# Order of the small input loads on the SP queue at the start of the convolution and sampled-attention stage

A Trainium2 kernel in raw Bass, reviewed for correctness before it was run.

## The reference

~~~python
import jax, jax.numpy as jnp
from jax import lax
import numpy as np
D_MODEL = 1024
BATCH = 1
SEQ = 1024
DEPTH = 2
DEC_BATCH = 8
DEC_SEQ = 8
PAST_LEN = 8192
PAGE_SIZE = 128
N_MIXERS = 2
N_ATT_LAYERS = (DEPTH + 1) // 2
N_DN_LAYERS = DEPTH // 2
EPS = 1e-6
N_HEADS = 8
HEAD_DIM = D_MODEL // N_HEADS
N_KV_HEADS = 2
GROUP = N_HEADS // N_KV_HEADS
ATT_WIDTH = N_HEADS * HEAD_DIM
IDX_HEADS = 8
IDX_DIM = 64
TOPK_MAX = 256
Q_BLOCK = 128
ATT_SIZES = (ATT_WIDTH, N_KV_HEADS * HEAD_DIM, N_KV_HEADS * HEAD_DIM, IDX_HEADS * IDX_DIM, IDX_DIM, IDX_HEADS, ATT_WIDTH)
ATT_IN = 2 * ATT_WIDTH + 2 * N_KV_HEADS * HEAD_DIM + IDX_HEADS * IDX_DIM + IDX_DIM + IDX_HEADS
DN_HEADS = 8
DN_DK = 128
DN_DV = 128
DN_WIDTH = DN_HEADS * DN_DV
CONV_W = 4
CONV_DIM = 2 * DN_HEADS * DN_DK + DN_WIDTH
CHUNK = 64
DN_IN = CONV_DIM + DN_WIDTH + 2 * DN_HEADS
kernel_name = 'dsa_gated_deltanet_hybrid_step'
def _rms_norm(x, gain):
    xf = x.astype(jnp.float32)
    y = xf * lax.rsqrt(jnp.mean(xf * xf, axis=-1, keepdims=True) + EPS)
    return (y * gain.astype(jnp.float32)).astype(x.dtype)
def _l2norm(x):
    xf = x.astype(jnp.float32)
    return xf * lax.rsqrt(jnp.sum(xf * xf, axis=-1, keepdims=True) + EPS)
def _split(p, sizes):
    offs, acc = [], 0
    for s in sizes[:-1]:
        acc += s
        offs.append(acc)
    return jnp.split(p, offs, axis=-1)
def _gather_rows(rows, idx):
    return jax.vmap(lambda r, i: r[i])(rows, idx)
def _gated_out(o, gate, w_out):
    return (o * jax.nn.silu(gate)) @ w_out
def _att_project(xn, w_in, q_gain, k_gain, ik_gain):
    B, T, _ = xn.shape
    q, k, v, iq, ik, iw, gate = _split(xn @ w_in, ATT_SIZES)
    q = _rms_norm(q.reshape(B, T, N_HEADS, HEAD_DIM), q_gain) * (HEAD_DIM ** -0.5)
    k = _rms_norm(k.reshape(B, T, N_KV_HEADS, HEAD_DIM), k_gain)
    v = v.reshape(B, T, N_KV_HEADS, HEAD_DIM)
    iq = iq.reshape(B, T, IDX_HEADS, IDX_DIM)
    ik = _rms_norm(ik, ik_gain)
    iw = iw * (IDX_HEADS ** -0.5 * IDX_DIM ** -0.5)
    return q, k, v, iq, ik, iw, gate
def _indexer_topk(iq, iw, ik, q_pos, topk):
    L = ik.shape[1]
    s = jnp.einsum('bthd,bld->bthl', iq.astype(jnp.float32), ik.astype(jnp.float32))
    score = jnp.einsum('bth,bthl->btl', iw.astype(jnp.float32), jax.nn.relu(s))
    admissible = jnp.arange(L)[None, None, :] <= q_pos[None, :, None]
    score = jnp.where(admissible, score, -jnp.inf)
    _, idx = lax.top_k(score, topk)
    return idx, idx <= q_pos[None, :, None]
def _sparse_attend(q, k_sel, v_sel, valid):
    B, T = q.shape[:2]
    qg = q.reshape(B, T, N_KV_HEADS, GROUP, HEAD_DIM).astype(jnp.float32)
    logits = jnp.einsum('btgrd,btkgd->btgrk', qg, k_sel.astype(jnp.float32))
    logits = jnp.where(valid[:, :, None, None, :], logits, -jnp.inf)
    p = jax.nn.softmax(logits, axis=-1)
    o = jnp.einsum('btgrk,btkgd->btgrd', p, v_sel.astype(jnp.float32))
    return o.reshape(B, T, ATT_WIDTH).astype(q.dtype)
def _att_prompt(q, k, v, iq, iw, ik):
    B, S = q.shape[:2]
    nb = S // Q_BLOCK
    topk = min(TOPK_MAX, S // 4)
    def to_blocks(a):
        return jnp.swapaxes(a.reshape(B, nb, Q_BLOCK, *a.shape[2:]), 0, 1)
    def block(args):
        qb, iqb, iwb, pos = args
        idx, valid = _indexer_topk(iqb, iwb, ik, pos, topk)
        return _sparse_attend(qb, _gather_rows(k, idx), _gather_rows(v, idx), valid)
    pos = jnp.arange(S).reshape(nb, Q_BLOCK)
    out = lax.map(block, (to_blocks(q), to_blocks(iq), to_blocks(iw), pos))
    return jnp.swapaxes(out, 0, 1).reshape(B, S, ATT_WIDTH)
def _att_sample(q, k, v, iq, iw, ik, cache_k, cache_v, cache_idx_k, page_table, layer):
    B, T = q.shape[:2]
    past = page_table.shape[1] * PAGE_SIZE
    ik_past = cache_idx_k[page_table][..., layer, :].reshape(B, past, IDX_DIM)
    ik_all = jnp.concatenate([ik_past.astype(ik.dtype), ik], axis=1)
    q_pos = past + jnp.arange(T)
    idx, valid = _indexer_topk(iq, iw, ik_all, q_pos, min(TOPK_MAX, (past + T) // 4))
    in_past = idx < past
    pidx = jnp.minimum(idx, past - 1)
    phys = jax.vmap(lambda pt, pg: pt[pg])(page_table, pidx // PAGE_SIZE)
    off = pidx % PAGE_SIZE
    nidx = jnp.clip(idx - past, 0, T - 1)
    def select(cache, new):
        old = cache[phys, off][:, :, :, layer]
        return jnp.where(in_past[..., None, None], old.astype(new.dtype), _gather_rows(new, nidx))
    return _sparse_attend(q, select(cache_k, k), select(cache_v, v), valid)
def _short_conv(x, buf, w):
    T = x.shape[1]
    xp = jnp.concatenate([buf.astype(x.dtype), x], axis=1)
    y = sum(xp[:, i:i + T] * w[i] for i in range(CONV_W))
    return jax.nn.silu(y), xp[:, T:]
def _gated_delta_chunked(q, k, v, g, beta, S0):
    B, T, H, _ = q.shape
    n = -(-T // CHUNK)
    pad = n * CHUNK - T
    def blocks(a):
        a = jnp.pad(a, [(0, 0), (0, pad)] + [(0, 0)] * (a.ndim - 2))
        return a.reshape(B, n, CHUNK, H, -1).transpose(1, 0, 3, 2, 4)
    qc, kc, vc = blocks(q), blocks(k), blocks(v)
    gc, bc = blocks(g[..., None])[..., 0], blocks(beta[..., None])[..., 0]
    incl = jnp.tril(jnp.ones((CHUNK, CHUNK), bool))
    strict = jnp.tril(jnp.ones((CHUNK, CHUNK), bool), k=-1)
    eye = jnp.eye(CHUNK, dtype=jnp.float32)
    def step(S, inp):
        qb, kb, vb, gb, bb = inp
        gcum = jnp.cumsum(gb, axis=-1)
        diff = gcum[..., :, None] - gcum[..., None, :]
        decay = jnp.exp(jnp.where(incl, diff, -jnp.inf))
        kk = jnp.einsum('bhid,bhjd->bhij', kb, kb)
        a_mat = bb[..., :, None] * kk * jnp.where(strict, decay, 0.0)
        rhs = bb[..., None] * (vb - jnp.exp(gcum)[..., None] * jnp.einsum('bhcd,bhdv->bhcv', kb, S))
        u = lax.linalg.triangular_solve(eye + a_mat, rhs, left_side=True, lower=True, unit_diagonal=True)
        qk = jnp.einsum('bhid,bhjd->bhij', qb, kb) * decay
        o = jnp.exp(gcum)[..., None] * jnp.einsum('bhcd,bhdv->bhcv', qb, S) + jnp.einsum('bhij,bhjv->bhiv', qk, u)
        glast = gcum[..., -1]
        S_new = jnp.exp(glast)[..., None, None] * S + jnp.einsum(
            'bhcd,bhcv->bhdv', kb * jnp.exp(glast[..., None] - gcum)[..., None], u)
        return S_new, o
    S_fin, o = lax.scan(step, S0, (qc, kc, vc, gc, bc))
    o = o.transpose(1, 0, 3, 2, 4).reshape(B, n * CHUNK, H, -1)[:, :T]
    return o, S_fin
def _dn_branch(xn, S0, conv_buf, w_in, conv_w, A_log, dt_bias, o_gain, w_out):
    B, T, _ = xn.shape
    qkv, z, b, a = _split(xn @ w_in, (CONV_DIM, DN_WIDTH, DN_HEADS, DN_HEADS))
    qkv, new_buf = _short_conv(qkv, conv_buf, conv_w)
    q, k, v = _split(qkv, (DN_HEADS * DN_DK, DN_HEADS * DN_DK, DN_WIDTH))
    q = _l2norm(q.reshape(B, T, DN_HEADS, DN_DK)) * (DN_DK ** -0.5)
    k = _l2norm(k.reshape(B, T, DN_HEADS, DN_DK))
    v = v.reshape(B, T, DN_HEADS, DN_DV).astype(jnp.float32)
    beta = jax.nn.sigmoid(b.astype(jnp.float32))
    g = -jnp.exp(A_log.astype(jnp.float32)) * jax.nn.softplus(a.astype(jnp.float32) + dt_bias.astype(jnp.float32))
    o, S_new = _gated_delta_chunked(q, k, v, g, beta, S0.astype(jnp.float32))
    o = _rms_norm(o, o_gain).astype(xn.dtype).reshape(B, T, DN_WIDTH)
    return _gated_out(o, z, w_out), S_new.astype(S0.dtype), new_buf
def setup_inputs(seed: int = 0) -> dict:
    key = jax.random.key(seed)
    ks = jax.random.split(key, 24)
    n_pages = PAST_LEN // PAGE_SIZE
    n_pool = (5 * DEC_BATCH * n_pages) // 4
    def nrm(k, shape, scale=1.0):
        return scale * jax.random.normal(k, shape, jnp.float32)
    page_table = jax.random.permutation(ks[7], n_pool)[: DEC_BATCH * n_pages].reshape(DEC_BATCH, n_pages).astype(jnp.int32)
    dt = jnp.exp(jax.random.uniform(ks[20], (N_DN_LAYERS, DN_HEADS), jnp.float32, np.log(1e-3), np.log(1e-1)))
    return {
        'x_prompt': nrm(ks[0], (BATCH, SEQ, D_MODEL)),
        'x_sample': nrm(ks[1], (DEC_BATCH, DEC_SEQ, D_MODEL)),
        'cache_k': nrm(ks[2], (n_pool, PAGE_SIZE, N_ATT_LAYERS, N_KV_HEADS, HEAD_DIM)),
        'cache_v': nrm(ks[3], (n_pool, PAGE_SIZE, N_ATT_LAYERS, N_KV_HEADS, HEAD_DIM)),
        'cache_idx_k': nrm(ks[4], (n_pool, PAGE_SIZE, N_ATT_LAYERS, IDX_DIM)),
        'state_dn_S': nrm(ks[5], (DEC_BATCH, N_DN_LAYERS, DN_HEADS, DN_DK, DN_DV), 0.1),
        'state_dn_conv': nrm(ks[6], (DEC_BATCH, N_DN_LAYERS, CONV_W - 1, CONV_DIM)),
        'page_table': page_table,
        'att_norm': 1.0 + nrm(ks[8], (N_ATT_LAYERS, D_MODEL), 0.05),
        'att_w_in': nrm(ks[9], (N_ATT_LAYERS, D_MODEL, ATT_IN), D_MODEL ** -0.5),
        'att_q_gain': 1.0 + nrm(ks[10], (N_ATT_LAYERS, HEAD_DIM), 0.05),
        'att_k_gain': 1.0 + nrm(ks[11], (N_ATT_LAYERS, HEAD_DIM), 0.05),
        'att_ik_gain': 1.0 + nrm(ks[12], (N_ATT_LAYERS, IDX_DIM), 0.05),
        'att_w_out': nrm(ks[13], (N_ATT_LAYERS, ATT_WIDTH, D_MODEL), ATT_WIDTH ** -0.5),
        'dn_norm': 1.0 + nrm(ks[14], (N_DN_LAYERS, D_MODEL), 0.05),
        'dn_w_in': nrm(ks[15], (N_DN_LAYERS, D_MODEL, DN_IN), D_MODEL ** -0.5),
        'dn_conv_w': nrm(ks[16], (N_DN_LAYERS, CONV_W, CONV_DIM), CONV_W ** -0.5),
        'dn_A_log': jnp.log(jax.random.uniform(ks[17], (N_DN_LAYERS, DN_HEADS), jnp.float32, 1.0, 16.0)),
        'dn_dt_bias': dt + jnp.log(-jnp.expm1(-dt)),
        'dn_o_gain': 1.0 + nrm(ks[18], (N_DN_LAYERS, DN_DV), 0.05),
        'dn_w_out': nrm(ks[19], (N_DN_LAYERS, DN_WIDTH, D_MODEL), DN_WIDTH ** -0.5),
    }
def reference(x_prompt, x_sample, cache_k, cache_v, cache_idx_k, state_dn_S, state_dn_conv, page_table,
              att_norm, att_w_in, att_q_gain, att_k_gain, att_ik_gain, att_w_out,
              dn_norm, dn_w_in, dn_conv_w, dn_A_log, dn_dt_bias, dn_o_gain, dn_w_out):
    y_p, y_s = x_prompt, x_sample
    kp, vp, ikp, ks_, vs_, iks = [], [], [], [], [], []
    Sp, cp, Ss, cs = [], [], [], []
    for i in range(DEPTH):
        l = i // N_MIXERS
        if i % N_MIXERS == 0:
            xn = _rms_norm(y_p, att_norm[l])
            q, k, v, iq, ik, iw, gate = _att_project(xn, att_w_in[l], att_q_gain[l], att_k_gain[l], att_ik_gain[l])
            y_p = y_p + _gated_out(_att_prompt(q, k, v, iq, iw, ik), gate, att_w_out[l])
            kp.append(k); vp.append(v); ikp.append(ik)
            xn = _rms_norm(y_s, att_norm[l])
            q, k, v, iq, ik, iw, gate = _att_project(xn, att_w_in[l], att_q_gain[l], att_k_gain[l], att_ik_gain[l])
            o = _att_sample(q, k, v, iq, iw, ik, cache_k, cache_v, cache_idx_k, page_table, l)
            y_s = y_s + _gated_out(o, gate, att_w_out[l])
            ks_.append(k); vs_.append(v); iks.append(ik)
        else:
            xn = _rms_norm(y_p, dn_norm[l])
            B = xn.shape[0]
            S0 = jnp.zeros((B, DN_HEADS, DN_DK, DN_DV), xn.dtype)
            buf0 = jnp.zeros((B, CONV_W - 1, CONV_DIM), xn.dtype)
            out, S_new, buf_new = _dn_branch(xn, S0, buf0, dn_w_in[l], dn_conv_w[l], dn_A_log[l], dn_dt_bias[l], dn_o_gain[l], dn_w_out[l])
            y_p = y_p + out
            Sp.append(S_new); cp.append(buf_new)
            xn = _rms_norm(y_s, dn_norm[l])
            out, S_new, buf_new = _dn_branch(xn, state_dn_S[:, l], state_dn_conv[:, l], dn_w_in[l], dn_conv_w[l], dn_A_log[l], dn_dt_bias[l], dn_o_gain[l], dn_w_out[l])
            y_s = y_s + out
            Ss.append(S_new); cs.append(buf_new)
    k_prompt = jnp.stack(kp, axis=2)
    v_prompt = jnp.stack(vp, axis=2)
    idx_k_prompt = jnp.stack(ikp, axis=2)
    k_sample = jnp.stack(ks_, axis=2)
    v_sample = jnp.stack(vs_, axis=2)
    idx_k_sample = jnp.stack(iks, axis=2)
    dn_S_prompt = jnp.stack(Sp, axis=1)
    dn_conv_prompt = jnp.stack(cp, axis=1)
    dn_S_sample = jnp.stack(Ss, axis=1)
    dn_conv_sample = jnp.stack(cs, axis=1)
    return (y_p, y_s, k_prompt, v_prompt, idx_k_prompt, k_sample, v_sample, idx_k_sample,
            dn_S_prompt, dn_conv_prompt, dn_S_sample, dn_conv_sample)
_drawn_inputs = setup_inputs
def setup_inputs(seed=0):
    import zlib
    import numpy as np
    out = dict(_drawn_inputs(seed))
    spreads = {}
    factors = {'att_q_gain': 8.0}
    for name, (base, spread) in spreads.items():
        noise = np.random.default_rng([zlib.crc32(name.encode()), seed]).standard_normal(out[name].shape)
        drawn = base * np.exp(spread * noise) if base else spread * noise
        out[name] = __import__('jax').numpy.asarray(drawn.astype(out[name].dtype))
    for name, factor in factors.items():
        out[name] = (out[name] * factor).astype(out[name].dtype)
    return out
~~~

## The kernel before

This version passed the check below.

Parts that the change does not touch are left out, as marked.

~~~python
from contextlib import ExitStack
import numpy as np
import concourse.bass as bass
from concourse import mybir
F32 = mybir.dt.float32
I32 = mybir.dt.int32
U32 = mybir.dt.uint32
ALU = mybir.AluOpType
ACT = mybir.ActivationFunctionType
AX = mybir.AxisListType
P = 128
DM = 1024
KT = DM // P
SEQ = 1024
NT = SEQ // P + 1
ROWS = NT * P
DB, DS = 8, 8
NS = DB * DS
PAST = 8192
PAGE = 128
NPG = PAST // PAGE
POOLN = 640
H, G, HD = 8, 2, 128
GRP = H // G
IH, ID = 8, 64
TOPK = 256
EPS = 1e-6
NB = SEQ // P
FREE = TOPK // P
KM = [P * i * (i + 1) // 2 for i in range(NB + 1)]
CONV = 3072
CW_TAPS = 4
BIG = 1e30
Q0, K0, V0 = 0, 1024, 1280
IQ0, IK0, IW0, G0 = 1536, 2048, 2112, 2120
ATT_IN = 3144
GROUPS = ((2, 3), (4, 5, 6, 7))
SEARCH = [(group, k) for group in GROUPS for k in range(32 + len(group))]
TOPK_IN = {"index": (0, 3), "index_late": (3, 6), "sample_scores": (6, 40), "heads": (34 + 32, len(SEARCH))}
SIGN_FROM = 40 - 34
NX = 3 * TOPK // 8
NX_P, NX_L, NX_B = 55, 87, 90
NX_C = 0
WR = 3
KEYS, RPG = 16, 8
SEQ_ORDER = (0, 1, 4, 5, 2, 3, 6, 7)
NGI = PAST // (KEYS * P)
RING = 8
FRONT = {"tri": "c_tri", "blk": "c_blk", "m1c": "c_m1", "m2c": "c_m2", "lev": "c_lev", "bsel": "c_bsel", "i16": "c_i16", "b16": "c_b16"}
# ... lines 50 to 53 left out
def new_sem(nc, env, name):
    s = nc.alloc_semaphore(name=name)
# ... lines 56 to 164 left out
def index_project(nc, env):
    d, keep = env["dram"], env["keep"]
    NTRIO = NT // 3
    XR = 3
    NEW = DS // 2
    with ExitStack() as ctx:
        def sb(name, shape, dt=F32):
            return ctx.enter_context(nc.sbuf_tensor(name, shape, dt))
# ... lines 173 to 197 left out
        tpb = ctx.enter_context(nc.psum_tensor("tp_x", [P, 2, 4, P], F32))
        ikp = ctx.enter_context(nc.psum_tensor("ik_ps", [P, 2, 512], F32))
        kq = ctx.enter_context(nc.psum_tensor("iq_key_score", [P, 4, 512], F32))
# ... lines 201 to 217 left out
        EARLY, LATE = range(FREE, 5), range(5, NB)
        SHARE = first_duo[EARLY.stop] // 4
# ... lines 220 to 534 left out
def sample_scores(nc, env):
    d, keep = env["dram"], env["keep"]
    HALF = PAST // 2
    NEW = DS // 2
    CW = 512
    RB = 4
    with ExitStack() as ctx:
        def sb(name, shape, dt=F32):
            return ctx.enter_context(nc.sbuf_tensor(name, shape, dt))
        def sem(name):
            return new_sem(nc, env, name)
        cmn = sb("new_causal", [P, NEW])
        kTs = sb("kTs", [P, 4, CW])
        rl = sb("relu_s", [P, RB, 2, CW])
        junk = sb("junk_topk_s", [P, 18 * P])
        tps = ctx.enter_context(nc.psum_tensor("tps", [P, 2, 4, P], F32))
        sps = ctx.enter_context(nc.psum_tensor("sps", [P, 2, 2, CW], F32))
        rps = ctx.enter_context(nc.psum_tensor("rps", [P, 2, CW], F32))
# ... lines 553 to 562 left out
        NSTEP = 2 * NGI * DB
        NPAIR = NSTEP // 2
        CHUNKS = NSTEP // DB
# ... lines 566 to 575 left out
        def _(sp):
            sp.dma_start(cmn[:], d["c_new_causal"]).then_inc(loads, 16)
            wv = d["att_w_in"].rearrange("l (k p) n -> p (l k) n", p=P)
            sp.dma_start(wa[:, :, 0:512], wv[:, :, K0:K0 + 512]).then_inc(wa_in[0], 16)
# ... lines 580 to 667 left out
        def _(dve):
# ... lines 669 to 671 left out
            dve.wait_ge(red_done, NPAIR // 2 + 1)
            link(dve.tensor_tensor(scores[:, HALF:HALF + NEW], rps[:, 0, 0:NEW], cmn[:], ALU.add))
def head_project(nc, env, between):
    d, keep = env["dram"], env["keep"]
    m, NC, ACC = NT, 5, 6
    QK = (H + G) * HD
    with ExitStack() as ctx:
        def sb(name, shape, dt=F32):
            return ctx.enter_context(nc.sbuf_tensor(name, shape, dt))
# ... lines 681 to 698 left out
        tpb = ctx.enter_context(nc.psum_tensor("tpb", [P, 2, 4, P], F32))
        acc = ctx.enter_context(nc.psum_tensor("acc", [P, ACC, 512], F32))
# ... lines 701 to 709 left out
        NST = 4
        def stored(par, times):
            return 16 * (NST * times + (1 if par == 0 else 0))
        DUO = ((0, 1), (2, 2), (3, 4))
# ... lines 714 to 1030 left out
def prompt_attend(nc, env, between):
    d, keep = env["dram"], env["keep"]
    ident, kT, v_nat, key_mask, wo = (keep[k] for k in ("ident", "kT", "v_nat", "key_mask", "wo"))
    NH = NB * H
    LR = 3
    OG_AT, Y_AT = 3, 6
    PAIRS = NB // 2
    ORDER = ("11", "S2", "S1", "12", "S3", "S4", "22")
    LAST_ORDER = ("11", "12", "S2", "S1", "S3", "S4", "22")
    SQUARE_AT, NORM_AT = 3, 6
    with ExitStack() as ctx:
        def sb(name, shape, dt=F32):
            return ctx.enter_context(nc.sbuf_tensor(name, shape, dt))
# ... lines 1044 to 1059 left out
        ring = ctx.enter_context(nc.psum_tensor("ring", [P, 2, SEQ], F32))
        tpb = ctx.enter_context(nc.psum_tensor("tp_blk", [P, 2, 4, P], F32))
        ops = ctx.enter_context(nc.psum_tensor("o_blk", [P, 2, 512], F32))
# ... lines 1063 to 1083 left out
        LAST_HALF = 2 * NB - 1
# ... lines 1085 to 1499 left out
KR, EARLY_KEYS = 8, 4
# ... lines 1501 to 1511 left out
def dn_inputs(nc, env, between):
    d, keep = env["dram"], env["keep"]
    ident, xT = keep["ident"], keep["xT"]
    XR = 3
    CH = [(CONV, 512), (CONV + 512, 512), (CONV + 1024, 16)]
    with ExitStack() as ctx:
        def sb(name, shape, dt=F32):
            return ctx.enter_context(nc.sbuf_tensor(name, shape, dt))
# ... lines 1520 to 1533 left out
        acc = ctx.enter_context(nc.psum_tensor("acc_dn", [P, 6, 512], F32))
# ... lines 1535 to 1549 left out
        PAIRS, PRODUCTS = NB // 2, 7
# ... lines 1551 to 1854 left out
                dve.tensor_tensor(th[:, 1, 0:512], u2, bank(p, 0), ALU.subtract).then_inc(c21_ok, 1)
            def rounds(a, e):
                between(dve, NX_B + a, NX_B + e)
            rounds(0, 2)
            norm(2)
            inputs()
            norm(3)
            rounds(2, 3)
            sums_a(1)
            norm(4)
            rounds(3, 4)
            norm(5)
            sums_b(1)
            rounds(4, 5)
            def row_numbers():
                phys, phys2 = sel["phys"], sel["phys2"].rearrange("p (u k) -> p u k", u=2)
                link(dve.tensor_tensor(phys2[:, 0, :], phys2[:, 0, :], phys2[:, 1, :], ALU.add))
                link(dve.tensor_copy(phys, phys2[NS:, 0, :]))
                link(dve.tensor_tensor(phys, phys, phys2[0:NS, 0, :], ALU.add))
                dve.scalar_tensor_tensor(phys, phys, float(PAGE), sel["of"], ALU.mult, ALU.add).then_inc(phys_ok, 1)
            for p in range(1, PAIRS):
                part1(p)
                if p + 1 < PAIRS:
                    sums_a(p + 1)
                if p == 1:
                    norm(6)
                    norm(7)
                    rounds(5, 6)
                elif p == 2:
                    page_hits(keep, sel, dve, link, 0)
                else:
                    page_sums(keep, sel, dve, link, 1)
                    row_numbers()
                part2(p)
                out12(p)
                if p == 2:
                    page_sums(keep, sel, dve, link, 0)
                elif p == 3:
                    dve.wait_ge(row_t, 1)
                    dve.tensor_copy(keep["rowidx"][:].bitcast(U32), turned_rows).then_inc(row_ok, 1)
                out21(p)
                if p + 1 < PAIRS:
                    sums_b(p + 1)
                if p == 1:
                    merged()
                elif p == 2:
                    page_hits(keep, sel, dve, link, 1)
            n = NB - 1
            dve.wait_ge(th_ok, gated(n))
            dve.wait_ge(st[n % 2], 16 * (n // 2))
            dve.wait_ge(gz_ok, n)
            dve.tensor_tensor(gz[:, n % 2, :].rearrange("p (h e) -> p h e", h=H), th[:, n % 2, :].rearrange("p (h e) -> p h e", h=H),
                              go[:].unsqueeze(1).broadcast_to([P, H, HD]), ALU.mult).then_inc(gz_ok, 1)
            x11, x12, x22 = xT[:, half1, 0:512], xT[:, half1, 512:1024], xT[:, half2, 512:1024]
            t1, t2 = keep["w_out_s"][:, half1, :], keep["w_out_s"][:, half2, :]
            link(dve.tensor_tensor(t1, x12, x11, ALU.subtract))
            link(dve.tensor_tensor(t2, x22, t1, ALU.subtract))
def page_hits(keep, sel, dve, link, u):
    found = keep["scores"][:, 0:NPG // 4 * TOPK].rearrange("p (g k) -> p g k", k=TOPK)
    for g in range(NPG // 4):
        n = u * NPG // 4 + g
        ins = dve.tensor_scalar(found[:, g, :], sel["pg2"], float(n), sel["ptf"][:, n:n + 1], ALU.is_equal, ALU.mult)
    link(ins)
def page_sums(keep, sel, dve, link, u):
    found = keep["scores"][:, 0:NPG // 4 * TOPK].rearrange("p (g k) -> p g k", k=TOPK)
    phys2 = sel["phys2"].rearrange("p (u k) -> p u k", u=2)
    for g in (8, 4, 2):
        link(dve.tensor_tensor(found[:, 0:g, :], found[:, 0:g, :], found[:, g:2 * g, :], ALU.add))
    link(dve.tensor_tensor(phys2[:, u, :], found[:, 0, :], found[:, 1, :], ALU.add))
def conv_attend(nc, env, between):
    d, keep = env["dram"], env["keep"]
    ident, xT, kTn, cw, og = (keep[k] for k in ("ident", "xT", "kT_new", "conv_w", "og_s"))
    top_v, top_i = keep["top_v"], keep["top_i"]
    w, cw_n, ba, al, dtb = (keep[k] for k in ("w_ch", "conv_w_nat", "ba", "a_log", "dt_bias"))
    beta, g_dec = keep["beta"][:, 1:, :], keep["g"][:, 1:, :]
    NCH = CONV // P
    YR = 3
    VR, TR = 12, 8
    QT = 16
    NQT = NS // QT
    STRIPS = 4
    QUADS = NS // STRIPS
    DIAG = 32 + H
    PROBS, WEIGH, OUT, AHEAD = 4, 4, 3, 4
    NU = NS + QT + WEIGH + OUT
    PAIRS = NCH // 2
    PRODUCTS = 7
    POINTS = 4 + PRODUCTS * (PAIRS - 1)
    FIRST = 3
    LAST = POINTS - 1
    HEADS_AT, MASKS_AT = 1, 5
    GATES_AT = 2
    weight = [1 + (QT + AHEAD <= j < NS) for j in range(NU)]
    def point(j):
        return FIRST + (LAST - FIRST) * sum(weight[:j]) // sum(weight)
    point_of = [point(j) for j in range(NU)]
    def units(k):
        return [j for j in range(NU) if point_of[j] == k]
    def pair_point(i, r):
        return 4 + PRODUCTS * (i - 1) + r
    def made(i, r):
        return PRODUCTS * (i - 1) + r + 1
    with ExitStack() as ctx:
        def sb(name, shape, dt=F32):
            return ctx.enter_context(nc.sbuf_tensor(name, shape, dt))
        def sem(name):
            return new_sem(nc, env, name)
        t1 = sb("t1_g", [P, NB, H])
        t2 = sb("t2_g", [P, NB, H])
        xp = sb("x_pad", [P, 2, 3 + SEQ])
        tail = sb("tail", [P, 3, NCH])
        sums = sb("weight_sums", [P, 4, 4, P])
        y = sb("y_ch", [P, YR, SEQ])
        nb = sb("new_buf", [3 * NCH, P])
        t4 = sb("input_sum4", [P, 4, 512])
        p1, p5, u1, u2 = (sb(k, [P, 512]) for k in ("prod1", "prod5", "u1_ch", "u2_ch"))
        sel = keep["sel"]
        key = sel["key"]
        bias = sb("slot_bias", [NS, TOPK])
        seln = sb("sel_new", [NS, DS])
        selb = sb("sel_bias", [NS, 4, DS])
        eq = sb("expand_q", [NS, 4, P])
        cmn = sb("new_allowed", [P, 32])
        rowidx = keep["rowidx"][:].bitcast(U32).rearrange("p (c q) -> p c q", c=2)
        mask_s = sb("mask_s", [P, 4, TOPK])
        mask_n = sb("mask_n", [P, 4, 32])
        qs = sb("qs", [P, H, NS])
        qTq = sb("qTq", [P, NS, H])
        qpad = sb("q_padded", [P, G, STRIPS, STRIPS * DIAG])
        ppad = sb("p_padded", [P, 2, STRIPS, STRIPS * DIAG])
        kt_first = sb("keys_turned", [P, 4, 512])
        hit = kt_first[0:NS].rearrange("p r (s k) -> p (r s) k", k=TOPK)
        vg = keep["home"][:, 0:VR * 512].rearrange("p (r c e) -> p r c e", c=2, e=256)
        kt_more = keep["home"][:, VR * 512:].rearrange("p (r n) -> p r n", n=512)
        kg = keep["scores"][:, 0:KR * 512].rearrange("p (r c e) -> p r c e", c=2, e=256)
        def turned_keys(j):
            return kt_first[:, j % TR, :] if j % TR < 4 else kt_more[:, j % TR - 4, :]
        vnew = sb("vnew", [32, NQT, HD])
        gnat = keep["y_t0"][0:NS, :]
        wo = [keep["w_out_s"][:], keep["scores"][:, 0:H * 512].rearrange("p (h n) -> p h n", h=H)]
        ws = keep["home"][:].rearrange("p (a k n) -> p a k n", a=2, k=KT)
        wo_in, ws_in = ([env["stores"][f"{k}{i}"] for i in range(2)] for k in ("wo_s_in", "ws_in"))
        xs_in, ys_done = env["stores"]["xs_in"], env["stores"]["ys_done"]
        gT = [t.rearrange("p (h q) -> p h q", h=GRP) for t in (top_v[:], top_i[:].bitcast(F32))]
        lg = sb("lg", [P, TOPK + 32])
        pr = sb("pr", [P, TOPK + 32])
        mx = sb("mx", [P, 1])
        rs = sb("rs", [P, 1])
        pTn = sb("pT_new", [32, 2, P])
        o_s = sb("o_rows", [P, G * HD])
        acc, mm = keep["acc_ch"], env["mm_ch"]
        acc2 = ctx.enter_context(nc.psum_tensor("acc_ch2", [P, 512], F32))
        bank = (acc[:, 0, :], acc[:, 1, :], acc2[:])
        tpk = ctx.enter_context(nc.psum_tensor("tpk", [P, 2, 512], F32))
        lgp = ctx.enter_context(nc.psum_tensor("lgp", [P, 512], F32))
        lgt = ctx.enter_context(nc.psum_tensor("lgt", [P, 512], F32))
        op = ctx.enter_context(nc.psum_tensor("op", [P, 512], F32))
        def weights(c):
            return w[:, c % 4, :, :]
        half1, half2 = slice(0, 4), slice(4, 8)
        b11, b21, b22 = xT[:, half1, 0:512], xT[:, half2, 0:512], xT[:, half2, 512:1024]
        t1x, t2x, t3x = keep["w_out_s"][:, half1, :], keep["w_out_s"][:, half2, :], xT[:, half1, 512:1024]
        S1, S2, S3, S4 = (sums[:, k, :, :] for k in range(4))
        w_in, cw_in = env["w_ch_in"] + [sem("w_ch3_in")], env["cw_in"]
        prod, p1_ok, p5_ok, c11_ok, s12_ok, s34_ok, t_ok, u1_ok, u2_ok, c22_ok, c12_ok, c21_ok = (
            sem("st_" + s) for s in ("prod", "p1_ok", "p5_ok", "c11_ok", "s12_ok", "s34_ok", "t_ok", "u1_ok", "u2_ok", "c22_ok", "c12_ok", "c21_ok"))
        ga, gb, ach = sem("g_act"), sem("g_dve"), sem("g_chain_act")
        cw_t, zero_ok, x_ok, tail_ok, tail_t, conv_ok, silu_ok = (
            sem("ch_" + s) for s in ("cw_t", "zero_ok", "x_ok", "tail_ok", "tail_t", "conv_ok", "silu_ok"))
        st = [env["stores"][f"qkv_out{u}"] for u in range(YR)]
        dch = sem("dve_chain_ch")
        mk_in, mask_done, mask_ok = (sem("sel_" + s) for s in ("mk_in", "mask_done", "mask_ok"))
        loads = sem("sa_loads")
        k_in = env["kg_in"]
        v_in = [sem(f"vg_in{i}") for i in range(VR // STRIPS)]
        pad_ok, qTq_ok, gT_done, gT_ok, kT_done, kT_ok, dot_done, lg_done, mx_ok, ex_ok, pr_ok, pt_done, pt_ok, v_read, os_ok, ot_done, o_ok = (
            sem("sa_" + s) for s in ("pad_ok", "qTq_ok", "gT_done", "gT_ok", "kT_done", "kT_ok", "dot_done", "lg_done", "mx_ok", "ex_ok", "pr_ok", "pt_done", "pt_ok", "v_read", "os_ok", "ot_done", "o_ok"))
        block = ctx.enter_context(nc.Block())
        cv = d["cache_v"].rearrange("n j l g e -> (n j) (l g e)")
        @block.sync
        def _(sp):
            wv = d["dn_w_in"].rearrange("l (k p) n -> p (l k) n", p=P)
            def load(c):
                if 4 <= c < 6:
                    sp.wait_ge(mm, 2 * (c - 3))
                elif c >= 6:
                    sp.wait_ge(prod, made(c // 2 - 2, 6))
                    sp.wait_ge(s34_ok, c // 2 - 2)
                sp.dma_start(weights(c), wv[:, :, c * P:(c + 1) * P]).then_inc(w_in[c % 4], 16)
            load(3)
            sp.dma_start(keep["dn_gain"][:], d["dn_norm_cols"]).then_inc(env["stores"]["dg_in"], 16)
            sp.dma_start(eq[:].rearrange("p a b -> p (a b)"), d["c_expand_q"]).then_inc(mk_in, 16)
            sp.dma_start(cmn[:], d["c_new_allowed"]).then_inc(mk_in, 16)
            sp.dma_start(qs[:], d["qT_d"][0:P, :].rearrange("p (a b) -> p a b", a=H)[:, :, 0:NS]).then_inc(loads, 16)
            sp.dma_start(gnat[:], d["gate_d"][0:NS, :]).then_inc(loads, 16)
            for g in range(G):
                sp.dma_start(vnew[g * QT:(g + 1) * QT, :, :],
                             d["v_all"][0:NS, g * HD:(g + 1) * HD].rearrange("(t q) e -> q t e", t=NQT)).then_inc(loads, 16)
            def store(c):
                sp.wait_ge(silu_ok, c + 1)
                sp.dma_start(d["qkv_d"][c][:, P:], y[:, c % YR, :]).then_inc(st[c % YR], 16)
            def unit_half(ready, a, half):
                sp.wait_ge(v_read, ready)
                sp.dma_start(ws[:, a, half, :], wv[:, half, a * 512:(a + 1) * 512]).then_inc(ws_in[a], 16)
            for i in range(1, PAIRS):
                if i + 1 < PAIRS:
                    load(2 * i + 2)
                    load(2 * i + 3)
                else:
                    unit_half(QUADS - 2, 0, half2)
                    sp.wait_ge(prod, made(i, 2))
                    sp.dma_start(wo[0], d["att_w_out"].rearrange("l (h p) n -> p (l h) n", p=P)[:, :, 0:512]).then_inc(wo_in[0], 16)
                store(2 * i - 2)
                store(2 * i - 1)
                if i == PAIRS - 2:
                    sp.wait_ge(gT_done, 1)
                    sp.dma_start(keep["y_t0"][:], d["x_all"][0:P, :]).then_inc(xs_in, 16)
                    sp.wait_ge(dot_done, QUADS)
                    sp.dma_start(wo[1], d["att_w_out"].rearrange("l (h p) n -> p (l h) n", p=P)[:, :, 512:1024]).then_inc(wo_in[1], 16)
                    sp.dma_start(ws[:, 1, half2, :], wv[:, half2, 512:1024]).then_inc(ws_in[1], 16)
            unit_half(QUADS - 1, 1, half1)
            unit_half(QUADS, 0, half1)
            sp.wait_ge(prod, made(PAIRS - 1, 6))
            sp.dma_start(keep["w_more_s"], wv[:, :, 1024:1536]).then_inc(env["stores"]["ws_in2"], 16)
            store(NCH - 2)
            store(NCH - 1)
            env["new_buf"] = nb[:]
        @block.gpsimd
        def _(pool):
            pool.memset(xp[:, :, 0:CW_TAPS - 1], 0.0).then_inc(zero_ok, 1)
            def keys(j):
                if j >= KR:
                    pool.wait_ge(kT_done, j - KR + 1)
                gather_keys_of(pool, env, j)
            def values(j):
                if j >= VR:
                    pool.wait_ge(v_read, (j - VR) // STRIPS + 1)
                for c in range(2):
                    pool.indirect_dma_start(vg[:, j % VR, c, :], None, cv,
                                            bass.IndirectOffsetOnAxis(ap=rowidx[:, c, query(j):query(j) + 1], axis=0)).then_inc(v_in[j // STRIPS % (VR // STRIPS)], 16)
            for j in range(EARLY_KEYS, NS + QT + AHEAD):
                if j < NS:
                    keys(j)
                if j == EARLY_KEYS:
                    pool.memset(qpad[:], 0.0).then_inc(pad_ok, 1)
                if j == 6:
                    pool.memset(ppad[:], 0.0).then_inc(pad_ok, 1)
                if j == QT + AHEAD:
                    pool.wait_ge(mask_ok, 1)
                if j >= QT + AHEAD:
                    values(j - QT - AHEAD)
        @block.tensor
        def _(pe):
            pe.wait_ge(cw_in, 16)
            pe.transpose(lgt[:, 0:4 * NCH], cw_n[:], ident[0:4 * NCH, 0:4 * NCH]).then_inc(cw_t, 1)
            def gates():
                pe.wait_ge(loads, 64)
                for h in range(H):
                    ins = pe.transpose(tpk[:, 0, h * NS:(h + 1) * NS], gnat[:, h * HD:(h + 1) * HD], ident[0:NS, 0:NS])
                ins.then_inc(gT_done, 1)
            def mask(t):
                pe.wait_ge(mask_ok, t + 1)
                pe.matmul(lgt[:, 0:TOPK], eq[:, t, :], bias[:], start=True, stop=True)
                pe.matmul(lgt[:, TOPK:TOPK + 32], eq[:, t, :], selb[:].rearrange("p a b -> p (a b)"), start=True, stop=True).then_inc(mask_done, 1)
            def turn(j):
                pe.wait_ge(k_in[j % KR], 32 * (j // KR + 1))
                if j >= 2:
                    pe.wait_ge(kT_ok, j - 1)
                elif j == 0:
                    pe.wait_ge(gT_ok, 1)
                for g in range(G):
                    for c in range(2):
                        a = (2 * g + c) * P
                        ins = pe.transpose(tpk[:, j % 2, a:a + P], kg[:, j % KR, c, g * HD:(g + 1) * HD], ident[:])
                ins.then_inc(kT_done, 1)
            def strip(n):
                return slice(32 * n, 32 * (n + 1))
            def dots(n):
                t, r = divmod(n, STRIPS)
                pe.wait_ge(kT_ok, STRIPS * (n + 1))
                if r == 0:
                    pe.wait_ge(qTq_ok, t + 1)
                    if t >= 1:
                        pe.wait_ge(mx_ok, t)
                for g in range(G):
                    for i in range(STRIPS):
                        k = turned_keys(STRIPS * n + i)[:, g * 2 * P:(g + 1) * 2 * P]
                        ins = pe.matmul(lgp[strip(i), 0:TOPK], qpad[:, g, i, 32 * r:32 * r + 32], k,
                                        start=(r == 0 and g == 0), stop=(r == STRIPS - 1 and g == G - 1))
                ins.then_inc(dot_done, 1)
            def new_logits(t):
                pe.matmul(lgp[:, TOPK:TOPK + 32], qTq[:, t * QT:(t + 1) * QT, :].rearrange("p a b -> p (a b)"),
                          kTn[:, :, t * QT:(t + 1) * QT], start=True, stop=True).then_inc(lg_done, 1)
            def turn_probs(t):
                pe.wait_ge(pr_ok, t + 1)
                if t >= 1:
                    pe.wait_ge(pt_ok, t)
                else:
                    pe.wait_ge(mask_ok, NQT + 1)
                if t >= 2:
                    pe.wait_ge(o_ok, t - 1)
                for c in range(2):
                    pe.transpose(lgt[:, c * P:(c + 1) * P], pr[:, c * P:(c + 1) * P], ident[:])
                pe.transpose(lgt[0:32, 256:256 + P], pr[:, TOPK:TOPK + 32], ident[:]).then_inc(pt_done, 1)
            def weigh(n):
                t, r = divmod(n, STRIPS)
                if r == 0:
                    pe.wait_ge(pt_ok, t + 1)
                    if t >= 1:
                        pe.wait_ge(os_ok, t)
                    pe.matmul(op[:, 0:G * HD], pTn[:, t % 2, :], vnew[:, t, :].unsqueeze(1).broadcast_to([32, G, HD]), start=True, stop=False, skip_group_check=True)
                pe.wait_ge(v_in[n % (VR // STRIPS)], 16 * 2 * STRIPS * (n // (VR // STRIPS) + 1))
                for c in range(2):
                    for i in range(STRIPS):
                        ins = pe.matmul(op[strip(i), 0:G * HD], ppad[:, c, i, 32 * r:32 * r + 32], vg[:, (STRIPS * n + i) % VR, c, :],
                                        start=False, stop=(r == STRIPS - 1 and c == 1), skip_group_check=True)
                ins.then_inc(v_read, 1)
            def turn_out(t):
                pe.wait_ge(os_ok, t + 1)
                pe.wait_ge(pt_ok, min(t + 2, NQT))
                for g in range(G):
                    ins = pe.transpose(lgt[:, g * HD:(g + 1) * HD], o_s[:, g * HD:(g + 1) * HD], ident[:])
                ins.then_inc(ot_done, 1)
            def unit(j):
                if j == 0:
                    turn(0)
                if j + 1 < NS:
                    turn(j + 1)
                if j < NS and j % STRIPS == STRIPS - 1:
                    dots(j // STRIPS)
                    if j % QT == QT - 1:
                        new_logits(j // QT)
                for t in range(NQT):
                    b = QT * (t + 1)
                    if j == b + PROBS:
                        turn_probs(t)
                    if j == b + WEIGH + QT - 1 + OUT:
                        turn_out(t)
                v = j - QT - WEIGH
                if 0 <= v < NS and v % STRIPS == STRIPS - 1:
                    weigh(v // STRIPS)
            def beside(at):
                if at == HEADS_AT:
                    gates()
                if MASKS_AT <= at < MASKS_AT + NQT:
                    mask(at - MASKS_AT)
                for j in units(at):
                    unit(j)
            def product(i, r, dst, left, right, first, last):
                for k in range(4):
                    ins = pe.matmul(dst, left[:, k, :], right[:, k, :], start=(first and k == 0), stop=(last and k == 3), skip_group_check=True)
                ins.then_inc(prod, 1)
                beside(pair_point(i, r))
            pe.wait_ge(w_in[1], 16)
            for s in range(2):
                if s == 1:
                    pe.wait_ge(x_ok, 1)
                for q in range(2):
                    for k in range(4 * q, 4 * q + 4):
                        ins = pe.matmul(bank[2 - 2 * s], weights(1)[:, k, :], xT[:, k, s * 512:(s + 1) * 512], start=(k == 0), stop=(k == KT - 1))
                    if q == 1:
                        ins.then_inc(mm, 1)
                    beside(2 * s + q)
            for i in range(1, PAIRS):
                a1, a2 = weights(2 * i), weights(2 * i + 1)
                pe.wait_ge(s12_ok, i)
                if i == 1:
                    pe.wait_ge(x_ok, 2)
                else:
                    pe.wait_ge(u2_ok, i - 1)
                product(i, 0, bank[1], S2, t2x, True, False)
                if i >= 2:
                    pe.wait_ge(c21_ok, i - 1)
                else:
                    pe.wait_ge(x_ok, 4)
                pe.wait_ge(w_in[2 * i % 4], 16 * (2 * i // 4 + 1))
                product(i, 1, bank[0], a1[:, half1, :], b11, True, False)
                if i >= 2:
                    pe.wait_ge(c12_ok, i - 1)
                product(i, 2, bank[2], S1, t1x, True, False)
                pe.wait_ge(p1_ok, i)
                product(i, 3, bank[0], a1[:, half2, :], b21, False, True)
                pe.wait_ge(s34_ok, i)
                pe.wait_ge(u1_ok, i)
                if i == 1:
                    pe.wait_ge(t_ok, 2)
                product(i, 4, bank[1], S3, t3x, False, True)
                pe.wait_ge(p5_ok, i)
                product(i, 5, bank[2], S4, b22, False, True)
# ... lines 2244 to 2351 left out
        def _(dve):
# ... lines 2353 to 2427 left out
            def masks(t):
                dve.wait_ge(mk_in, 32)
                dve.wait_ge(mask_done, t + 1)
                dve.tensor_copy(mask_s[:, t, :], lgt[:, 0:TOPK])
                dve.tensor_tensor(mask_n[:, t, :], lgt[:, TOPK:TOPK + 32], cmn[:], ALU.add).then_inc(mask_ok, 1)
            def pad_queries(t):
                for g in range(G):
# ... lines 2435 to 2545 left out
def dn_sample(nc, env):
    d, keep = env["dram"], env["keep"]
    ident, cw = keep["ident"], keep["conv_w"]
    NCH = CONV // P
    SEG = CW_TAPS - 1 + DS
    NB3 = DB * (CW_TAPS - 1)
    CG = 4
    NG = NCH // CG
    NR = CONV // 512
    with ExitStack() as ctx:
        def sb(name, shape, dt=F32):
            return ctx.enter_context(nc.sbuf_tensor(name, shape, dt))
        def sem(name):
            return new_sem(nc, env, "sm_" + name)
        HW = 256
        WS = 3
# ... lines 2562 to 2586 left out
        tps = ctx.enter_context(nc.psum_tensor("tp_s", [P, 512], F32))
        bps = ctx.enter_context(nc.psum_tensor("ba_ps", [P, 512], F32))
        acc = ctx.enter_context(nc.psum_tensor("acc_s", [P, 2, 512], F32))
        cbp = ctx.enter_context(nc.psum_tensor("cb_ps", [P, 2, 512], F32))
# ... lines 2591 to 2751 left out
        def _(dve):
            link = chain(dve, dch)
            dve.wait_ge(env["stores"]["dg_in"], 16)
            dve.wait_ge(tp_done, 1)
            dve.tensor_tensor(xT[:], tps[:].rearrange("p (k t) -> p k t", k=KT), keep["dn_gain"][:].unsqueeze(2).broadcast_to([P, KT, NS]), ALU.mult).then_inc(xT_ok, 1)
            dve.wait_ge(rs_ok, 1)
            dve.tensor_copy(rs[NS:, :], rs[0:NS, :]).then_inc(rs_ok, 1)
# ... lines 2759 to 2813 left out
def dn_scan(nc, env):
    d, keep = env["dram"], env["keep"]
    ident, beta, g = keep["ident"], keep["beta"], keep["g"]
    HG = H // 2
    BS = 16
    with ExitStack() as ctx:
        def sb(name, shape, dt=F32):
            return ctx.enter_context(nc.sbuf_tensor(name, shape, dt))
# ... lines 2822 to 2824 left out
        S = sb("S_p", [P, H, HD])
# ... lines 2826 to 2833 left out
        A = dec
        L = sb("L", [P, 2, H, P])
        T = sb("T", [P, H, P])
# ... lines 2837 to 2839 left out
        LN = H * NB
# ... lines 2841 to 2846 left out
        TT = sb("TT", [P, 2, H, P])
        Y = sb("Y", [P, H, P])
# ... lines 2849 to 2875 left out
        PA = ctx.enter_context(nc.psum_tensor("PA", [P, 4, 512], F32))
        PB = ctx.enter_context(nc.psum_tensor("PB", [P, 3, 512], F32))
        PY = ctx.enter_context(nc.psum_tensor("PY", [P, 512], F32))
# ... lines 2879 to 2897 left out
        STEPS = (1, 2)
        EARLY = 6
        PAIRS = DB // 2
# ... lines 2901 to 2974 left out
        STORED = ((), (0,), (4, 1), (5,), (2, 6), (3,), (7,), (), ())
        FIRST = [(what, r) for what in ("kt", "qt") for r in range(2)]
# ... lines 2977 to 3841 left out
def constants():
# ... lines 3843 to 3853 left out
    for tt in range(4):
        for r in range(P):
            e[16 * tt + r // 8, tt, r] = 1
    c["c_expand_q"] = e.reshape(NS, 4 * P)
    q, hh = p // 8, p % 8
    n = np.arange(32)
    ok = (hh[:, None] // GRP == n[None] // 16) & (q[:, None] // 8 == (n[None] % 16) // 8)
    c["c_new_allowed"] = np.where(ok, 0.0, -BIG)
    i, j = p[:, None], p[None]
    same = [i // DS == j // DS, np.ones((P, P), bool)]
# ... lines 3864 to 3870 left out
    c["c_i16"] = np.tile(np.eye(16).reshape(1, 256), (NS, 1))
# ... lines 3872 to 3874 left out
def build(nc, d):
    with ExitStack() as ctx:
        def sb(name, shape, dt=F32, c=ctx):
            return c.enter_context(nc.sbuf_tensor(name, shape, dt))
        keep = {"ident": sb("ident", [P, P]), "beta": sb("beta", [P, NT, H]), "g": sb("g", [P, NT, H])}
        stores = {k: ctx.enter_context(nc.semaphore(k)) for k in (
            "st0", "st1", "ik_out0", "ik_out1", "ik_out2", "iwl_out", "pa_once", "wz_in0", "dx_in0", "dx_in1", "dss_ok", "drs_ok", "dxn_ok", "wo_s_in0", "wo_s_in1", "xs_in", "dg_in", "ws_in0", "ws_in1", "ws_in2", "ys_done", "front_in", "q1_in", "gy1_in", "ss_in", "nbs_out", "extract", "y1_out0", "y1_out1", "z_out0", "z_out1",
            "qkv_out0", "qkv_out1", "qkv_out2", "qkv_out3", "qkv_out4", "qkv_out5", "nb_out", "y2_out0", "y2_out1", "s_out")}
        env = {"dram": d, "keep": keep, "stores": stores, "sems": []}
        late = ctx.enter_context(ExitStack())
        for name, shape, dt in (("top_v", [P, TOPK], F32), ("top_i", [P, TOPK], U32), ("og_s", [P, H, NS], F32), ("kT_new", [P, G, NS], F32),
                                ("xnT", [P, KT, NS + SEQ], F32)):
            keep[name] = late.enter_context(nc.sbuf_tensor(name, shape, dt, side="right"))
        keep["xT"] = keep["xnT"][:, :, NS:]
        late_rows = ctx.enter_context(ExitStack())
        keep["scores"] = late_rows.enter_context(nc.sbuf_tensor("scores", [P, PAST // 2 + DS // 2], F32, side="right"))
        with ExitStack() as att:
# ... lines 3892 to 3899 left out
            with ExitStack() as index:
# ... lines 3901 to 3905 left out
                keep["w_kvq"] = early.enter_context(nc.sbuf_tensor("w_kvq", [P, KT, 1024], F32, side="right"))
# ... lines 3907 to 3915 left out
            for name, shape in (("dn_ahead", [P, 3, DM]), ("w_z0", [P, KT, 512]), ("dn_ss", [P, 2, 1]), ("dn_rs", [P, 2, 1])):
                keep[name] = ahead_rows.enter_context(nc.sbuf_tensor(name, shape, F32, side="right"))
# ... lines 3918 to 3924 left out
        for name, shape in (("w_out_s", [P, H, 512]), ("home", [P, H * DM]), ("y_t0", [P, DM]), ("conv_w", [P, 4 * CONV // P]), ("dn_gain", [P, KT]), ("S_s", [P, DB // 2 * H, HD])):
            keep[name] = sampled.enter_context(nc.sbuf_tensor(name, shape, F32))
# ... lines 3927 to 3931 left out
        keep["acc_ch"] = ch_psum.enter_context(nc.psum_tensor("acc_ch", [P, 2, 512], F32))
# ... lines 3933 to 3949 left out
def kernel(**inputs):
# ... lines 3951 to 3961 left out
    ins["att_norm_cols"] = np.ascontiguousarray(a["att_norm"].reshape(KT, P).T)
    ins["dn_norm_cols"] = np.ascontiguousarray(a["dn_norm"].reshape(KT, P).T)
    ins.update(constants())
    for name, v in ins.items():
        arrays[f"in_{name}"] = v
        d[name] = nc.dram_tensor(f"in_{name}", v.shape, mybir.dt.from_np(v.dtype), kind="ExternalInput").ap()
# ... lines 3968 to 3972 left out
    for name, shape in scratch.items():
        d[name] = nc.dram_tensor(name, shape, F32, kind="Internal").ap()
    for name, shape in outs.items():
        d[name] = nc.dram_tensor(f"out_{name}", shape, F32, kind="ExternalOutput").ap()
# ... lines 3977 to 3985 left out
~~~

## The change

The stage opens with a run of small loads on the SP queue, and the first one TensorE needs is the gate rows, which `gates()` turns at point 1. The change issues the query, gate and new-value loads directly after `load(3)`. The DeltaNet gain, the row-expansion matrix and the new-key mask are needed only later, so they move behind. Destinations, sizes and semaphores stay the same, and TensorE should wait less at `pe.wait_ge(loads, 64)`.

~~~diff
--- before.py
+++ after.py
@@ -2041,16 +2041,16 @@
                     sp.wait_ge(prod, made(c // 2 - 2, 6))
                     sp.wait_ge(s34_ok, c // 2 - 2)
                 sp.dma_start(weights(c), wv[:, :, c * P:(c + 1) * P]).then_inc(w_in[c % 4], 16)
             load(3)
-            sp.dma_start(keep["dn_gain"][:], d["dn_norm_cols"]).then_inc(env["stores"]["dg_in"], 16)
-            sp.dma_start(eq[:].rearrange("p a b -> p (a b)"), d["c_expand_q"]).then_inc(mk_in, 16)
-            sp.dma_start(cmn[:], d["c_new_allowed"]).then_inc(mk_in, 16)
             sp.dma_start(qs[:], d["qT_d"][0:P, :].rearrange("p (a b) -> p a b", a=H)[:, :, 0:NS]).then_inc(loads, 16)
             sp.dma_start(gnat[:], d["gate_d"][0:NS, :]).then_inc(loads, 16)
             for g in range(G):
                 sp.dma_start(vnew[g * QT:(g + 1) * QT, :, :],
                              d["v_all"][0:NS, g * HD:(g + 1) * HD].rearrange("(t q) e -> q t e", t=NQT)).then_inc(loads, 16)
+            sp.dma_start(keep["dn_gain"][:], d["dn_norm_cols"]).then_inc(env["stores"]["dg_in"], 16)
+            sp.dma_start(eq[:].rearrange("p a b -> p (a b)"), d["c_expand_q"]).then_inc(mk_in, 16)
+            sp.dma_start(cmn[:], d["c_new_allowed"]).then_inc(mk_in, 16)
             def store(c):
                 sp.wait_ge(silu_ok, c + 1)
                 sp.dma_start(d["qkv_d"][c][:, P:], y[:, c % YR, :]).then_inc(st[c % YR], 16)
             def unit_half(ready, a, half):
~~~

## The check

The check is the build for the chip, then a run in the instruction-level simulator with its race detector on. The run must end, and the outputs must be finite and agree with the reference within bounds. The ways it can end:

A. it passes
B. a data race: two accesses to the same memory (SBUF, PSUM or DRAM) that nothing orders, a PSUM bank conflict among them
C. a semaphore race: a wait that different increments can meet, or an increment or clear that is not ordered with a wait and can change what the wait sees
D. deadlock or hang: instructions wait on each other for ever, whether the build finds the cycle, the simulator stops, or the run times out
E. NaN or inf turns up in an output or on the way
F. wrong values: finite, but they differ from the reference by more than the check allows
G. a read of memory that was never written or still holds another tile's data, or an access out of bounds
H. the build refuses the kernel: no space, an operand or instruction that the hardware rules do not allow, or a check of the builder such as low-precision accumulation
I. the chip stops the program with an error

## The review, before the run

Only the issue order of seven SP loads changes. What can break is a reader that was covered by the old order rather than by its own wait.

**Counts.**
- `loads` receives 16 from `qs`, 16 from `gnat` and 2 × 16 from `vnew`. That is 64, and `gates()` waits for 64.
- `mk_in` receives 16 from `eq` and 16 from `cmn`, and the wait is 32.
- `dg_in` receives 16, and the wait is 16.
- No increment is lost, and no SP wait sits among these loads, so no new cycle or semaphore ambiguity arises.

**`dn_gain`.** The reader shown is VectorE in `dn_sample`, behind `dve.wait_ge(env["stores"]["dg_in"], 16)`. Safe.

**`cmn`.** VectorE reads it in `masks(t)` after `dve.wait_ge(mk_in, 32)`. Safe.

**`qs`, `gnat`, `vnew`.** They are issued three loads earlier but still behind `load(3)` in the same block. No wait of SP stood between the old and new places, so the DRAM sources and the reuse of `y_t0` keep the ordering they had. TensorE reads `gnat` after `loads` reaches 64. Its later reads of `vnew` follow that wait in program order.

**`eq`.** This is the doubtful one. Its reader is TensorE, not VectorE: `pe.matmul(lgt[:, 0:TOPK], eq[:, t, :], bias[:], start=True, stop=True)`. The only wait in `mask(t)` is `pe.wait_ge(mask_ok, t + 1)`.

Trip t = 0 needs `mask_ok` at 1. `masks(0)` cannot supply that increment, because it first waits for `mask_done` at 1, which `mask(0)` itself raises. The first increment must therefore come from the omitted VectorE code that makes `bias` and `selb`. The only visible wait on `mk_in` is the one inside `masks(t)`, after TensorE has already used `eq`.

For t = 1 to 3, `mask_ok` at t + 1 comes from `masks(t - 1)`, which has waited for `mk_in`. Those trips are ordered, so only the first is exposed.

TensorE's waits before `mask(0)` at point 5, besides those of the key units at points 3 and 4 (`k_in`, `gT_ok`, `kT_ok`, `qTq_ok`), are:
- `cw_in`, `w_in[1]`, and `loads` at 64 at point 1;
- `x_ok` at 1, `s12_ok` at 1, `x_ok` at 2 and at 4;
- `w_in[2]` at 16, and `mask_ok` at 1.

None is `mk_in`. In the old order, `eq` and `cmn` preceded all four `loads` transfers on the SP queue. A checker that lets a later transfer's completion vouch for earlier ones on its queue would find `eq` covered by `pe.wait_ge(loads, 64)`. That explains how the earlier version could pass.

In the new order `eq` follows those transfers, so `loads` at 64 says nothing about it. After `cmn`, the next SP transfers are `load(4)` and `load(5)`, on `w_in[0]` and `w_in[1]`. TensorE's wait for the new `w_in[0]` count comes at i = 2, while all four masks run at points 5 to 8, inside i = 1. The qkv stores come later still. No later SP transfer covers the read.

The Trainium skill's DMA page says completion is not FIFO per issuing engine and that the full semaphore count is the guarantee. The old cover was weak, and now even that is gone.

**Values and timing.** The 128 KiB `eq` load probably lands before `bias` is ready, so stale data or NaN is unlikely. A happens-before detector would still report the unordered write and read.

**PSUM, shapes and build.** The `lgt` handoff is unchanged, as are layouts, dtypes and allocations. Numerics are unchanged if `eq` has landed.

**Least trust.** The SP write of `eq` against TensorE's read in `mask(0)`. It passes only if omitted code waits for `mk_in` before an increment that TensorE waits for ahead of `mask(0)`, such as the first `mask_ok`, or if the detector judges by simulated time.

Chances: A 0.32, B 0.60, C 0.02, D 0.01, E 0.01, F 0.01, G 0.02, H 0.005, I 0.005.

Forecast: B

## The result

The version failed with a data race.

~~~text
RaceCondition: Single-core race (core 0)
READ(expand_q) without proper synchronization with prior op WRITE(expand_q) that updates sel_mk_in to 16, but this READ only waited on sel_mk_in >= 0 since its last clear or decrement (8 increments before that are not counted). The prior op is SDMA packets on HWDGE queue of SP (qSPDynamicHW) engines 0,1,2,3,4,5,6,7,8,9,10,11,12,13,14,15 (#170 on engine 0).
Prior Instruction I-7490 :  SP DMACopy out=[dt.float32@expand_q_set:[[512, 64], [1, 512]]] in=[dt.float32@in_c_expand_q_set:[[512, 64], [1, 512]]] queue=qSPDynamicHW mode=Copy oob_is_err=True cce_op=AluOpType.bypass single_packet=False ant_dge_precooked=False  update:S[sel_mk_in]+=16
Current Instruction I-8554 :  PE Matmult wait:S[sel_mask_ok]>=1 out=[dt.float32@lgt_set:[[512, 128], [1, 256]]] in=[dt.float32@slot_bias_set:[[256, 64], [1, 256]], dt.float32@expand_q_set:[[512, 64], [1, 128]]] start_tensor_calc=True stop_tensor_calc=True tile_size=(64, 128) tile_position=(0, 0) 
  F
~~~

## The repair

A later version passed the same check. Against the failing version:

~~~diff
--- before.py
+++ after.py
@@ -2036,25 +2036,25 @@
             wv = d["dn_w_in"].rearrange("l (k p) n -> p (l k) n", p=P)
             def load(c):
                 if 4 <= c < 6:
                     sp.wait_ge(mm, 2 * (c - 3))
                 elif c >= 6:
                     sp.wait_ge(prod, made(c // 2 - 2, 6))
                     sp.wait_ge(s34_ok, c // 2 - 2)
                 sp.dma_start(weights(c), wv[:, :, c * P:(c + 1) * P]).then_inc(w_in[c % 4], 16)
             load(3)
+            sp.dma_start(eq[:].rearrange("p a b -> p (a b)"), d["c_expand_q"]).then_inc(mk_in, 16)
             sp.dma_start(qs[:], d["qT_d"][0:P, :].rearrange("p (a b) -> p a b", a=H)[:, :, 0:NS]).then_inc(loads, 16)
             sp.dma_start(gnat[:], d["gate_d"][0:NS, :]).then_inc(loads, 16)
             for g in range(G):
                 sp.dma_start(vnew[g * QT:(g + 1) * QT, :, :],
                              d["v_all"][0:NS, g * HD:(g + 1) * HD].rearrange("(t q) e -> q t e", t=NQT)).then_inc(loads, 16)
             sp.dma_start(keep["dn_gain"][:], d["dn_norm_cols"]).then_inc(env["stores"]["dg_in"], 16)
-            sp.dma_start(eq[:].rearrange("p a b -> p (a b)"), d["c_expand_q"]).then_inc(mk_in, 16)
             sp.dma_start(cmn[:], d["c_new_allowed"]).then_inc(mk_in, 16)
             def store(c):
                 sp.wait_ge(silu_ok, c + 1)
                 sp.dma_start(d["qkv_d"][c][:, P:], y[:, c % YR, :]).then_inc(st[c % YR], 16)
             def unit_half(ready, a, half):
                 sp.wait_ge(v_read, ready)
                 sp.dma_start(ws[:, a, half, :], wv[:, half, a * 512:(a + 1) * 512]).then_inc(ws_in[a], 16)
             for i in range(1, PAIRS):
                 if i + 1 < PAIRS:
~~~

## Which parts matter

Each of these was run through the same check:

- only the part of the repair at lines 2045 to 2045 (from `sp.dma_start(qs[:], d["qT_d"][0:P, :].rearrange("p (a b) -> p a b", a=`) of the failing version: failed with a data race ("RaceCondition: Single-core race (core 0) / WRITE(expand_q) without proper synchronization with prior op WRITE(expand_q) that updates sel_mk_in to 16, but this WRITE only waited on sel_mk_in >= 0 since its last clear or decrement (8 increments before that are not counted). Both are SDMA packets (numbered per (queue, engine) ring, over the whole run, in the order their producers registered them): prior is packets on HWDGE queue of SP (qSPDynamicHW) engines 0,1,2,3,4,5,6,7,8,9,10,11,12,13,14,15 (#165 on engine 0); current is packets on HWDGE queue of SP (qS")
- only the part of the repair at lines 2051 to 2051 (from `sp.dma_start(eq[:].rearrange("p a b -> p (a b)"), d["c_expand_q"]).the`) of the failing version: read memory that it had not written, or went out of bounds ("RuntimeError: Attempt to read data for sbuf tensor expand_q (id: 126) accessed memory that's potentially conflicting with /   - dn_ahead (line 3916, ")

## Why

**The fault.** TensorE reads `eq` in `mask(t)` with `pe.matmul(lgt[:, 0:TOPK], eq[:, t, :], bias[:], start=True, stop=True)`. The only wait there is `pe.wait_ge(mask_ok, t + 1)`. The load of `eq` raises `mk_in`, and the code shown waits for `mk_in` only in VectorE's `masks(t)`.

For t = 0 that wait comes too late. `masks(0)` raises `mask_ok` only after `mask_done` reaches 1, which `mask(0)` itself raises. The first `mask_ok` increment therefore comes from omitted code. The message shows that it carries no wait on `mk_in`: the read had only `sel_mk_in >= 0`.

**The instruction in the message.** The matmul waits for `sel_mask_ok` >= 1. With `t + 1` = 1 this is `mask(0)`, called at point 5, at the end of `product(1, 1)`.

**Why the old order passed.** After `load(3)`, SP issued `dn_gain`, `eq`, `cmn`, `qs`, `gnat` and the two `vnew` loads. TensorE passed `pe.wait_ge(loads, 64)` at point 1, before `mask(0)`. Those four transfers followed `eq` on the same queue, so their full count also vouched for `eq`.

**Why the new order fails.** SP issues `qs`, `gnat`, two `vnew`, `dn_gain`, then `eq`. A count of 64 on `loads` now concerns only transfers issued before `eq`. After `cmn`, the next SP transfers are `load(4)` and `load(5)`. TensorE needs the new `w_in[0]` count only at i = 2, after the masks of points 5 to 8. Nothing orders the write before the read.

**The repair.** It moves one load: `eq` goes back in front of `qs`. TensorE's waits are unchanged, and this version passes, so the position relative to the `loads` transfers decides. `dn_gain` and `cmn` stay behind in the passing version, so moving them was harmless; their readers wait on `dg_in` and `mk_in`.

The two halves are one move, and neither stands alone:
- With only the insertion, `eq` is loaded twice and the second write races with the first.
- With only the deletion, `eq` is never loaded, and the read meets bytes that conflict with `dn_ahead`.

The packet numbers agree with the move. The early `eq` is #165 on engine 0 and the late one #170. The late one has five transfers in front of it that the early one has behind it.

**Cure or silence.** It is a cure by the rules shown, though an indirect one. The message lists all 16 engines for `eq`. The `loads` transfers have outer dimensions of 128, 64 and 16, which also give 16 engines. The Trainium skill's page "DMA: Bandwidth & Descriptors" says the semaphore increment is a strongly ordered write, landing after every earlier write of that SDMA engine. All 64 increments on `loads` therefore imply that `eq` has landed.

The dependence stays implicit, and another reordering would break it again. A direct form is `pe.wait_ge(mk_in, 32)` in `mask(t)` before the first matmul (not run). It must be 32, because `eq` and `cmn` share the semaphore and 16 could mix increments of both.

**Not settled.** The meaning of the "8 increments" in the message is not explained, and the omitted code that first raises `mask_ok`, and the engine it runs on, are not visible.

## On a chip

It could do harm: `mask(0)` may read `eq` before its 128 KiB have landed, and stale bytes would then give a wrong mask with no error. Whether the timing ever allows this was not run. The hazard rests on the code and on the Trainium skill's page "DMA: Bandwidth & Descriptors", by which a full completion count, the transfer's own or that of a later transfer covering the same engines, shows that data has landed.

## The review in hindsight

The review chose the right letter and named the exact write and read. The deciding step was to ask, for each moved load, which engine reads it and which wait that engine itself performs. For `eq` the review found that `masks(0)` cannot supply the first `mask_ok`, listed TensorE's waits up to point 5, and saw "None is `mk_in`". It then found the old cover in `pe.wait_ge(loads, 64)`, which the repair confirms.

One flaw is real: "The old cover was weak". The review cited the rule that completion is not FIFO per issuing engine without working out the engine counts. The outer dimensions 64 for `eq` and 128, 64 and 16 for the `loads` transfers give 16 engines each. The strongly ordered semaphore write then made the old order sound, though fragile. The page's warning concerns a later transfer on fewer engines than the earlier one.

## What to carry to other kernels

When loads on one queue are reordered, list the readers of each moved load and check that each reader's own waits reach that load's semaphore. A wait for a later transfer on the same queue can cover an earlier load without naming it, and moving that load behind the transfer removes the cover although every count still adds up. Such cover holds for the whole of the earlier load only if the later transfer's semaphore increments are posted by every SDMA engine that the earlier one used; a wait for the load's own full count, with every transfer that shares its semaphore counted in, does not depend on the order of issue.
